# A change to a kernel

A Trainium2 kernel in Tile. Each change is traced through the code before it is run; then its result is given, and at the end why.

## The inputs

From the reference program:

~~~python
D_MODEL = 1024
BATCH = 1
SEQ = 2048
DEPTH = 1
N_HEADS = 16
HEAD_DIM = D_MODEL // N_HEADS
N_MIXERS = 2
CHUNK = 64
LEFT_CHUNKS = 8
BAND = (LEFT_CHUNKS + 1) * CHUNK
REL_CLIP = 128
N_REL = (CHUNK - 1) + REL_CLIP + 1
Q_BLOCK = 128
D_FF = int(math.ceil(D_MODEL * 8 / 3 / 256) * 256)
N_A_LAYERS = (DEPTH + N_MIXERS - 1) // N_MIXERS
RMS_EPS = 1e-6
kernel_name = "hybrid_chunkattn_stickbreak_trunk"
_drawn_inputs = setup_inputs
def setup_inputs(seed: int = 0) -> dict:
    key = jax.random.key(seed)
    ks = jax.random.split(key, 12)
    d, f = D_MODEL, D_FF
    nrm = lambda k, shape, fan: jax.random.normal(k, shape, jnp.float32) * (fan ** -0.5)
    gain = lambda k: 1.0 + 0.02 * jax.random.normal(k, (DEPTH, d), jnp.float32)
    return {
        "x": jax.random.normal(ks[0], (BATCH, SEQ, d), jnp.float32),
        "g_pre_mix": gain(ks[1]),
        "g_post_mix": gain(ks[2]),
        "w_qkv": nrm(ks[3], (DEPTH, d, 3 * d), d),
        "w_o": nrm(ks[4], (DEPTH, d, d), d),
        "rel_bias": 0.5 * jax.random.normal(ks[5], (N_A_LAYERS, N_HEADS, N_REL), jnp.float32),
        "g_pre_ffn": gain(ks[6]),
        "g_post_ffn": gain(ks[7]),
        "w_gate": nrm(ks[8], (DEPTH, d, f), d),
        "w_up": nrm(ks[9], (DEPTH, d, f), d),
        "w_down": nrm(ks[10], (DEPTH, f, d), f),
    }
def setup_inputs(seed=0):
    import zlib
    import numpy as np
    out = dict(_drawn_inputs(seed))
    spreads = {}
    factors = {'g_post_mix': 3.414, 'g_pre_ffn': 3.305, 'g_post_ffn': 4.957}
    for name, (base, spread) in spreads.items():
        noise = np.random.default_rng([zlib.crc32(name.encode()), seed]).standard_normal(out[name].shape)
        drawn = base * np.exp(spread * noise) if base else spread * noise
        out[name] = __import__('jax').numpy.asarray(drawn.astype(out[name].dtype))
    for name, factor in factors.items():
        out[name] = (out[name] * factor).astype(out[name].dtype)
    return out
~~~

## The kernel

This version passes the check below.

~~~python
from contextlib import ExitStack
import concourse.bass as bass
import concourse.tile as tile
from concourse import mybir
from concourse._compat import with_exitstack
from concourse.masks import make_identity
F32 = mybir.dt.float32
F32R = mybir.dt.float32r
AF = mybir.ActivationFunctionType
ALU = mybir.AluOpType
PSUM = bass.MemoryType.PSUM
DRAM = bass.MemoryType.DRAM
P = 128
D = 1024
SEQ = 2048
NH = 16
NPAIR = NH // 2
DFF = 2816
KT = D // P
HALF = 512
GROUP = 2 * HALF
NG = SEQ // GROUP
NF = DFF // P
LEFT = 4
N_REL = 192
EXT = 768
EPS = 1e-6
BIG = 1.0e38
C512 = 0.216
C256 = 0.110
QK_COST = 2 * KT * 3 * C512
V_COST = 4 * KT * 3 * C256
@with_exitstack
def trunk(
    ctx: ExitStack,
    tc: tile.TileContext,
    x: bass.AP,
    gains: bass.AP,
    w_a: bass.AP,
    w_o: bass.AP,
    rel_bias: bass.AP,
    w_gu: bass.AP,
    w_d: bass.AP,
    out: bass.AP,
):
    nc = tc.nc
    pe, act, dve, pool, sp = nc.tensor, nc.scalar, nc.vector, nc.gpsimd, nc.sync
    const = ctx.enter_context(tc.tile_pool(name="const", bufs=1))
    dram = ctx.enter_context(tc.tile_pool(name="dram", bufs=1, space=DRAM))
    wp = ctx.enter_context(tc.tile_pool(name="wp", bufs=2))
    hp = ctx.enter_context(tc.tile_pool(name="hp", bufs=2))
    xp = ctx.enter_context(tc.tile_pool(name="xp", bufs=2))
    ps = ctx.enter_context(tc.tile_pool(name="ps", bufs=2, space=PSUM))
    ident = const.tile([P, P], F32, name="ident")
    make_identity(nc, ident)
    neg_half = const.tile([P, 1], F32, name="neg_half")
    dve.memset(neg_half, -0.5)
    ones = const.tile([P, 1], F32, name="ones")
    dve.memset(ones, 1.0)
    gt = const.tile([P, 4, KT], F32, name="gt")
    sp.dma_start(gt, gains)
    PRE_MIX, POST_MIX, PRE_FFN, POST_FFN = range(4)
    x1_d = [dram.tile([P, KT, HALF], F32, name=f"x1_{i}") for i in range(2 * NG)]
    attn_d = [[dram.tile([P, HALF], F32, name=f"attn_{p}_{i}") for p in range(NPAIR)] for i in range(2 * NG)]
    khist_d = [[dram.tile([P, 2, HALF], F32, name=f"kh_{p}_{g}") for p in range(NPAIR)] for g in range(NG - 1)]
    vhist_d = [[dram.tile([P, 4, 256], F32, name=f"vh_{j}_{g}") for j in range(NPAIR // 2)] for g in range(NG - 1)]
    n_bounce = [0]
    ext_d = dram.tile([NH, EXT], F32, name="ext_d")
    with tc.tile_pool(name="extp", bufs=1) as extp:
        ext = extp.tile([NH, EXT], F32, name="ext")
        dve.memset(ext, 0.0)
        sp.dma_start(ext[:, 64 : 64 + N_REL], rel_bias)
        dve.tensor_copy(
            ext[:, 64 + N_REL :],
            ext[:, 63 + N_REL : 64 + N_REL].to_broadcast([NH, EXT - 64 - N_REL]),
        )
        sp.dma_start(ext_d, ext)
    plan = []
    for g in range(NG):
        plan += [w_a[n] for n in range(3 * NPAIR // 2)]
        plan += [w_o[c] for c in range(4)] * 2
    for g in range(NG):
        for c in range(NF // 2):
            plan += [w_gu[2 * c], w_gu[2 * c + 1], w_d[c]]
    ready = []
    def fetch():
        n = len(ready)
        if n == len(plan):
            return
        hi = wp.tile([P, 2048], F32R, tag="whi", name=f"whi_{n}")
        lo = wp.tile([P, 2048], F32R, tag="wlo", name=f"wlo_{n}")
        for c in range(2):
            s = slice(c * 1024, c * 1024 + 1024)
            raw = wp.tile([P, 1024], F32, tag="raw", name=f"raw_{n}_{c}", bufs=1)
            sp.dma_start(raw, plan[n][:, s])
            act.activation(hi[:, s], raw, AF.Copy)
            dve.tensor_tensor(lo[:, s], raw, hi[:, s].bitcast(F32), op=ALU.subtract)
        ready.append((hi, lo))
    taken = [0]
    def take(kk, ahead=True):
        n = taken[0]
        taken[0] += 1
        if len(ready) == n:
            fetch()
        if ahead:
            fetch()
        return tuple(w.rearrange("p (k c) -> p k c", k=kk) for w in ready[n])
    def products(pt, a_hi, a_lo, b_hi, b_lo, first, last):
        pe.matmul(pt, a_hi, b_hi, start=first, stop=False)
        pe.matmul(pt, a_hi, b_lo, start=False, stop=False)
        pe.matmul(pt, a_lo, b_hi, start=False, stop=last)
    def scratch(name):
        return xp.tile([P, 640], F32, tag="sc", name=name, bufs=4)
    def add_square(src, total, first, eng):
        if first:
            act.activation(total, src, AF.Square)
            return
        sq = scratch("sq")[:, :HALF]
        act.activation(sq, src, AF.Square)
        eng.tensor_tensor(total, total, sq, op=ALU.add)
    def rstd_rows(total, dst):
        pt = ps.tile([P, HALF], F32, tag="mm", name="pssq")
        for b in range(4):
            pe.matmul(pt[:, b : b + 1], total[:, b * P : b * P + P], ones, start=True, stop=True)
        m = const.tile([P, 4], F32, tag="ms", name="ms", bufs=2)
        dve.tensor_scalar(m, pt[:, 0:4], 1.0 / D, EPS, op0=ALU.mult, op1=ALU.add)
        r = const.tile([P, 4], F32, tag="rs", name="rs", bufs=2)
        pool.tensor_tensor(r, m, neg_half.to_broadcast([P, 4]), op=ALU.pow)
        d = dram.tile([4, P], F32, name=f"rstd_{n_bounce[0]}")
        n_bounce[0] += 1
        sp.dma_start(d.rearrange("b t -> t b"), r)
        e = d[0:1, 0:1]
        sp.dma_start(dst, bass.AP(tensor=e.tensor, offset=e.offset, ap=[[0, P], [1, HALF]]))
    class Prep:
        def __init__(self, src, gain):
            self.src, self.gain = src, gain
        def load(self, eng=None):
            t = xp.tile([P, 10 * HALF], F32, tag="big", name="prep", bufs=1)
            self.t = t.rearrange("p (k c) -> p k c", k=10)
            for k in range(KT):
                sp.dma_start(self.t[:, k, :], self.src[:, k, :])
                add_square(self.t[:, k, :], self.t[:, 8, :], k == 0, eng or pool)
        def rstd(self):
            rstd_rows(self.t[:, 8, :], self.t[:, 9, :])
        def write(self, name):
            ht = hp.tile([P, 2, KT, HALF], F32R, tag="ht", name=name)
            for k in range(KT):
                h = self.t[:, k, :]
                dve.scalar_tensor_tensor(
                    h, h, gt[:, self.gain, k : k + 1], self.t[:, 9, :], op0=ALU.mult, op1=ALU.mult
                )
                act.activation(ht[:, 0, k, :], h, AF.Copy)
                dve.tensor_tensor(ht[:, 1, k, :], h, ht[:, 0, k, :].bitcast(F32), op=ALU.subtract)
            return ht
    class Post:
        def __init__(self, y, nrm, gain, res, dst):
            self.y, self.gain, self.res, self.dst = y, gain, res, dst
            self.total = nrm
        def square(self, dt, src, eng=None):
            add_square(src, self.total, dt == 0, eng or pool)
        def rstd(self):
            rstd_rows(self.total, self.total)
        def write(self, eng=None):
            for dt in range(KT):
                y = self.y[dt]
                io = xp.tile([P, HALF], F32, tag="io", name="res", bufs=3)
                sp.dma_start(io, self.res[:, dt, :])
                dve.scalar_tensor_tensor(
                    y, y, gt[:, self.gain, dt : dt + 1], self.total, op0=ALU.mult, op1=ALU.mult
                )
                (eng or pool).tensor_tensor(io, io, y, op=ALU.add)
                sp.dma_start(self.dst[:, dt, :], io)
    heads = (slice(0, 64), slice(64, 128))
    phase = {}
    hts = {}
    ats = {}
    qs, ks, vs, bias = {}, {}, {}, {}
    def bias_tile(h):
        t = phase["ap"].tile([P, 640], F32, tag="bias", name=f"bias{h}", bufs=3)
        e = ext_d[h : h + 1, 0:1]
        sp.dma_start(t, bass.AP(tensor=e.tensor, offset=e.offset, ap=[[1, P], [1, 640]]))
        pool.memset(t[0:64, 0:64], -BIG)
        pool.memset(t[64:128, 576:640], -BIG)
        return t
    def v_job(g, s, j, whi, wlo):
        ap, ht = phase["ap"], hts[s]
        if s == 0 and g > 0:
            v = ap.tile([P, 4, 256], F32, tag="v", name=f"vh_{g}_{j}", bufs=5)
            sp.dma_start(v, vhist_d[g - 1][j])
            vs[g, -1, j] = v
        v = ap.tile([P, 4, 256], F32, tag="v", name=f"v_{g}_{s}_{j}", bufs=5)
        for t2 in range(2):
            pt = ps.tile([P, 2, 256], F32, tag="mm", name="pv_")
            for u in range(2):
                c = slice((2 * t2 + u) * P, (2 * t2 + u) * P + P)
                for k in range(KT):
                    products(
                        pt[:, u, :], ht[:, 0, k, c], ht[:, 1, k, c], whi[:, k, :], wlo[:, k, :],
                        k == 0, k == KT - 1,
                    )
                    yield 3 * C256
            act.activation(v[:, 2 * t2 : 2 * t2 + 2, :], pt, AF.Copy)
        vs[g, s, j] = v
        if s == 1 and g + 1 < NG:
            sp.dma_start(vhist_d[g][j], v)
    def qk_job(g, s, p, whi, wlo, middle=None, end=None):
        ap, ht = phase["ap"], hts[s]
        q = ap.tile([P, 3, HALF], F32R, tag="q", name=f"q_{g}_{s}_{p}", bufs=2)
        here = slice((s + 1) * HALF, (s + 2) * HALF)
        a, b = heads
        for which in range(2):
            pt = ps.tile([P, HALF], F32, tag="mm", name="pqk")
            c = slice(which * P, which * P + P)
            for k in range(KT):
                products(
                    pt, whi[:, k, c], wlo[:, k, c], ht[:, 0, k, :], ht[:, 1, k, :], k == 0, k == KT - 1
                )
                yield 3 * C512
                if which == 0 and k == KT // 2 and middle:
                    middle()
            if which == 0:
                act.activation(q[a, 0, :], pt[a, :], AF.Copy, scale=0.125)
                act.activation(q[b, 1, :], pt[b, :], AF.Copy, scale=0.125)
                for h, own in enumerate(heads):
                    dve.scalar_tensor_tensor(
                        q[own, 2, :], pt[own, :], 0.125, q[own, h, :].bitcast(F32),
                        op0=ALU.mult, op1=ALU.subtract,
                    )
                act.activation(q[b, 0, :], pt[a, :], AF.Copy, scale=0.125)
                act.activation(q[a, 1, :], pt[b, :], AF.Copy, scale=0.125)
            else:
                if end:
                    end()
                if s == 0:
                    kk = ap.tile([P, 2, 3 * HALF], F32R, tag="k", name=f"k_{g}_{p}", bufs=2)
                    ks[g, p] = kk
                    if g > 0:
                        sp.dma_start(kk[:, :, 0:HALF].bitcast(F32), khist_d[g - 1][p])
                kk = ks[g, p]
                for h, (own, other) in enumerate(((a, b), (b, a))):
                    act.activation(kk[own, h, here], pt[own, :], AF.Copy)
                    dve.tensor_tensor(
                        kk[other, h, here], pt[own, :], kk[own, h, here].bitcast(F32), op=ALU.subtract
                    )
        qs[g, s, p] = q
        if s == 1 and g + 1 < NG:
            sp.dma_start(khist_d[g][p], kk[:, :, here].bitcast(F32))
    class Attend:
        def __init__(self, g, s, p):
            self.g, self.s, self.p = g, s, p
            self.prev = (g, s) != (0, 0)
            self.sc = {}
            self.pT = None
        def blocks(self, ib):
            if not self.prev:
                return [(r, r) for r in range(ib + 1)]
            return [(r, 4 - ib + r if r <= ib else r - 1 - ib) for r in range(5)]
        def scores(self, ib):
            g, s, p = self.g, self.s, self.p
            ap = phase["ap"]
            if (g, p, "bias") not in bias:
                bias[g, p, "bias"] = [bias_tile(2 * p + h) for h in range(2)]
            q, kk = qs[g, s, p], ks[g, p]
            cols = slice(ib * P, ib * P + P)
            if self.prev:
                n, k0 = 640, s * HALF + ib * P
                cuts = [(P, 512, 768), (768, 1024, 1408)]
            else:
                n, k0 = (ib + 1) * P, HALF
                cuts = [(0, n), (512, 512 + n)]
            st = phase["psa"].tile([P, 3 * HALF], F32, tag="S", name="st", bufs=1)
            for h in range(2):
                own = heads[h]
                c0 = cuts[h][0]
                for a, b in zip(cuts[h][:-1], cuts[h][1:]):
                    key = slice(k0 + a - c0, k0 + b - c0)
                    pe.matmul(st[:, a:b], q[:, h, cols], kk[:, h, key], start=True, stop=False)
                    pe.matmul(st[:, a:b], q[own, 2, cols], kk[own, h, key], start=False, stop=True)
                sc = scratch("sc")
                nmax = ap.tile([P, 1], F32, tag="nmax", name="nmax", bufs=4)
                rows = ap.tile([P, 2], F32, tag="rows", name="rows", bufs=4)
                t = bias[g, p, "bias"][h]
                rev = t[:, n - 1 :: -1] if n == 640 else t[:, 0:n][:, ::-1]
                dve.tensor_tensor_reduce(
                    out=sc[:, :n], in0=st[:, c0 : c0 + n], in1=rev, scale=-1.0, scalar=3.0e38,
                    op0=ALU.add, op1=ALU.min, accum_out=nmax,
                )
                act.activation(
                    sc[:, :n], sc[:, :n], AF.Exp, bias=nmax, scale=-1.0, accum_out=rows[:, 0:1]
                )
                dve.reciprocal(rows[:, 1:2], rows[:, 0:1])
                pool.tensor_scalar(
                    sc[:, :n], sc[:, :n], rows[:, 1:2], 1.0, op0=ALU.mult, op1=ALU.mult
                )
                self.sc[ib, h] = sc
        def transposed(self, ib, fill):
            if self.pT is None:
                t = xp.tile([P, 10 * HALF], F32, tag="big", name="pT", bufs=1)
                self.pT = t.rearrange("p (h r q) -> p h r q", h=2, r=5)
            cols = slice(ib * P, ib * P + P)
            sc = [self.sc.pop((ib, h)) for h in range(2)]
            blocks = self.blocks(ib)
            for h in range(2):
                part = blocks[:4]
                tt = phase["psa"].tile([P, 4, P], F32, tag="tt", name="tt", bufs=2)
                for u, (r, b) in enumerate(part):
                    pe.transpose(tt[:, u, :], sc[h][:, b * P : b * P + P], ident)
                dst = self.pT[:, h, 0 : len(part), cols]
                if h == 0:
                    dve.tensor_copy(dst, tt[:, : len(part), :])
                else:
                    act.activation(dst, tt[:, : len(part), :], AF.Copy)
            fill()
            if self.prev:
                r, b = blocks[4]
                tt = phase["psa"].tile([P, 4, P], F32, tag="tt", name="tt", bufs=2)
                for h in range(2):
                    pe.transpose(tt[:, h, :], sc[h][:, b * P : b * P + P], ident)
                dve.tensor_copy(self.pT[:, :, 4, cols], tt[:, 0:2, :])
        def output(self):
            g, s, p = self.g, self.s, self.p
            j = p // 2
            cur = vs[g, s, j]
            before = (vs[g, 0, j] if s else vs.get((g, -1, j))) if self.prev else None
            terms = [(0, cur, 0, 0, HALF)]
            for r in range(1, 5 if self.prev else 4):
                if self.prev:
                    terms.append((r, before, r - 1, 0, r * P))
                if r < 4:
                    terms.append((r, cur, r, r * P, HALF))
            po = phase["psa"].tile([P, HALF], F32, tag="po", name="po", bufs=1)
            for n, (r, v, kb, c0, c1) in enumerate(terms):
                for h in range(2):
                    c = (p % 2) * P + h * 64
                    pe.matmul(
                        po[heads[h], c0:c1], v[:, kb, c : c + 64], self.pT[:, h, r, c0:c1],
                        start=n == 0, stop=n == len(terms) - 1,
                    )
            if p < NPAIR - 1:
                ot = xp.tile([P, HALF], F32, tag="io", name="ot", bufs=3)
                dve.tensor_copy(ot, po)
                sp.dma_start(attn_d[2 * g + s][p], ot)
            else:
                at = ats[g, s]
                act.activation(at[:, 0, p, :], po, AF.Copy)
                dve.tensor_tensor(at[:, 1, p, :], po, at[:, 0, p, :].bitcast(F32), op=ALU.subtract)
            said.add(("pv", g, s, p))
    def gather(g, s):
        at = hp.tile([P, 2, KT, HALF], F32R, tag="ht", name=f"at_{g}_{s}")
        for p in range(NPAIR - 1):
            a = xp.tile([P, HALF], F32, tag="io", name="al", bufs=3)
            sp.dma_start(a, attn_d[2 * g + s][p])
            act.activation(at[:, 0, p, :], a, AF.Copy)
            dve.tensor_tensor(at[:, 1, p, :], a, at[:, 0, p, :].bitcast(F32), op=ALU.subtract)
        ats[g, s] = at
    def o_half(g, s, at_step):
        while (g, s) not in ats:
            yield None
        at = ats[g, s]
        ap = phase["ap"]
        if s == 0:
            ys = [ap.tile([P, 2, HALF], F32, tag="v", name=f"y_{c}", bufs=5) for c in range(5)]
            y = [ys[n // 2][:, n % 2, :] for n in range(10)]
        else:
            ys = [
                ap.tile([P, 6 * HALF], F32, tag="k", name=f"y_{c}", bufs=2).rearrange("p (k c) -> p k c", k=6)
                for c in range(2)
            ]
            y = [ys[n // 6][:, n % 6, :] for n in range(10)]
        i = 2 * g + s
        post = Post(y[:KT], y[8], POST_MIX, x[i], x1_d[i])
        for dt in range(KT):
            if dt % 2 == 0:
                whi, wlo = take(KT)
            if dt in at_step:
                at_step[dt]()
            pt = ps.tile([P, HALF], F32, tag="mm", name="py")
            c = slice((dt % 2) * P, (dt % 2) * P + P)
            for k in range(KT):
                while k == KT - 1 and ("pv", g, s, NPAIR - 1) not in said:
                    yield None
                products(
                    pt, whi[:, k, c], wlo[:, k, c], at[:, 0, k, :], at[:, 1, k, :], k == 0, k == KT - 1
                )
                yield 3 * C512
            act.activation(y[dt], pt, AF.Copy)
            post.square(dt, pt)
        posts[g, s] = post
    def gate_up(f, s, whi, wlo, middle=None, end=None):
        pts = []
        for which in range(2):
            pt = ps.tile([P, HALF], F32, tag="mm", name="pgu")
            c = slice(which * P, which * P + P)
            for k in range(KT):
                products(
                    pt, whi[:, k, c], wlo[:, k, c], hts[s][:, 0, k, :], hts[s][:, 1, k, :],
                    k == 0, k == KT - 1,
                )
                yield 3 * C512
                if which == 0 and k == KT // 2 and middle:
                    middle()
            pts.append(pt)
        if end:
            end()
        fp = phase["fp"]
        if f % 2 == 0 and s == 0:
            phase["a_hi"] = fp.tile([P, 2, GROUP], F32R, tag="ahi", name=f"ahi_{f}", bufs=2)
            phase["a_lo"] = fp.tile([P, 2, GROUP], F32R, tag="alo", name=f"alo_{f}", bufs=2)
        a_hi, a_lo = phase["a_hi"], phase["a_lo"]
        a = scratch("a")[:, :HALF]
        act.activation(a, pts[0], AF.Silu)
        dve.tensor_tensor(a, a, pts[1], op=ALU.mult)
        cols = slice(s * HALF, s * HALF + HALF)
        act.activation(a_hi[:, f % 2, cols], a, AF.Copy)
        dve.tensor_tensor(a_lo[:, f % 2, cols], a, a_hi[:, f % 2, cols].bitcast(F32), op=ALU.subtract)
    def down(c, whi, wlo, accs, posts=None, at_step=None):
        a_hi, a_lo = phase["a_hi"], phase["a_lo"]
        for n in range(2 * KT):
            s, dt = (n // KT, n % KT) if posts else (n % 2, n // 2)
            if at_step and n in at_step:
                at_step[n]()
            cols = slice(s * HALF, s * HALF + HALF)
            d = slice(dt * P, dt * P + P)
            pt = phase["psf"].tile([P, HALF], F32, tag="pd", name="pd", bufs=6)
            for k in range(2):
                products(
                    pt, whi[:, k, d], wlo[:, k, d], a_hi[:, k, cols], a_lo[:, k, cols], k == 0, k == 1
                )
            yield 6 * C512
            acc = accs[dt][:, cols]
            if c == 0:
                dve.tensor_copy(acc, pt)
            else:
                dve.tensor_tensor(acc, pt, acc, op=ALU.add)
            if posts:
                posts[s].square(dt, acc, dve)
    def run(*steps):
        def go():
            for f in steps:
                f()
        return go
    def dense():
        preps = [Prep(x[s], PRE_MIX) for s in range(2)]
        preps[0].load(dve)
        fetch()
        preps[0].rstd()
        hts[0] = preps[0].write("h_0_0")
        preps[1].load(dve)
        def write(n, name):
            def go():
                hts[n] = preps[n].write(name)
            return go
        for g in range(NG):
            for p in range(NPAIR):
                qw = take(KT, ahead=p > 0)
                if p == 0:
                    vw = take(KT, ahead=False)
                    steps = (preps[1].rstd,), (write(1, f"h_{g}_1"),)
                    if g > 0:
                        last = posts[g - 1, 1]
                        steps = (last.rstd, preps[1].rstd), (last.write, write(1, f"h_{g}_1"))
                    yield from qk_job(g, 0, 0, *qw, middle=run(*steps[0]), end=run(*steps[1]))
                    said.add(("qk", g, 0, 0))
                    yield from v_job(g, 0, 0, *vw)
                    yield from qk_job(g, 1, 0, *qw)
                    said.add(("qk", g, 1, 0))
                    fetch()
                    yield from v_job(g, 1, 0, *vw)
                    continue
                for s in range(2):
                    yield from qk_job(g, s, p, *qw)
                    said.add(("qk", g, s, p))
                if p % 2 == 0:
                    vw = take(KT)
                    for s in range(2):
                        yield from v_job(g, s, p // 2, *vw)
            yield from o_half(g, 0, {})
            n = 2 * (g + 1)
            preps = (
                [Prep(x[n + s], PRE_MIX) for s in range(2)]
                if g + 1 < NG
                else [Prep(x1_d[s], PRE_FFN) for s in range(2)]
            )
            yield from o_half(
                g, 1,
                {
                    1: posts[g, 0].rstd, 2: posts[g, 0].write, 3: preps[0].load, 5: preps[0].rstd,
                    6: write(0, f"h_{g + 1}_0"), 7: preps[1].load,
                },
            )
        for g in range(NG):
            accs = None
            for c in range(NF // 2):
                last = c == NF // 2 - 1
                for f in (2 * c, 2 * c + 1):
                    w = take(KT)
                    hooks = [{}, {}]
                    if f == 0 and g == 0:
                        post = posts[NG - 1, 1]
                        hooks[0] = dict(
                            middle=run(post.rstd, preps[1].rstd),
                            end=run(post.write, write(1, "h2_0_1"), close_attention),
                        )
                    elif f == 0:
                        post = posts["f", g - 1, 1]
                        hooks[0] = dict(middle=post.rstd, end=run(post.write))
                    elif g + 1 < NG and f == NF - 2:
                        preps = [Prep(x1_d[2 * (g + 1) + s], PRE_FFN) for s in range(2)]
                        hooks[0] = dict(middle=preps[0].load)
                        hooks[1] = dict(end=preps[0].rstd)
                    elif g + 1 < NG and f == NF - 1:
                        hooks[0] = dict(end=write(0, f"h2_{g + 1}_0"))
                        hooks[1] = dict(end=preps[1].load)
                    for s in range(2):
                        yield from gate_up(f, s, *w, **hooks[s])
                if accs is None:
                    accs = [
                        phase["fp"].tile([P, GROUP], F32, tag=f"acc{dt}", name=f"acc_{g}_{dt}", bufs=1)
                        for dt in range(KT)
                    ]
                w = take(2)
                if not last:
                    yield from down(c, *w, accs)
                    continue
                mine = []
                for s in range(2):
                    nrm = phase["fp"].tile([P, HALF], F32, tag="nrm", name=f"nrm_{g}_{s}", bufs=2)
                    cols = slice(s * HALF, s * HALF + HALF)
                    mine.append(
                        Post(
                            [a[:, cols] for a in accs], nrm,
                            POST_FFN, x1_d[2 * g + s], out[2 * g + s],
                        )
                    )
                    posts["f", g, s] = mine[-1]
                steps = {10: mine[0].rstd, 12: mine[0].write}
                if g + 1 < NG:
                    steps[6] = preps[1].rstd
                    steps[8] = write(1, f"h2_{g + 1}_1")
                yield from down(c, *w, accs, mine, steps)
        end = posts["f", NG - 1, 1]
        end.rstd()
        end.write(dve)
    def open_ffn():
        phase["fp"] = stack_f.enter_context(tc.tile_pool(name="fp", bufs=2))
        phase["psf"] = stack_f.enter_context(tc.tile_pool(name="psf", bufs=2, space=PSUM))
    def close_attention():
        stack_a.close()
        open_ffn()
    said = set()
    posts = {}
    stack_a, stack_f = ExitStack(), ExitStack()
    ctx.enter_context(tc.manual_schedule(engines={mybir.EngineType.PE}))
    phase["ap"] = stack_a.enter_context(tc.tile_pool(name="ap", bufs=2))
    phase["psa"] = stack_a.enter_context(tc.tile_pool(name="psa", bufs=2, space=PSUM))
    work = dense()
    spent = [0.0]
    owed = [0.0]
    def fill(t):
        owed[0] += t
        while owed[0] > 0:
            c = next(work)
            if c is None:
                owed[0] = 0.0
                return
            spent[0] += c
            owed[0] -= c
    def until(key):
        while key not in said:
            c = next(work)
            assert c is not None, key
            spent[0] += c
            owed[0] -= c
    for g in range(NG):
        until(("qk", g, 0, 0))
        spent[0] = owed[0] = 0.0
        jobs = [Attend(g, i % 2, i // 2) for i in range(2 * NPAIR)]
        due, total = [], 0.0
        for p in range(NPAIR):
            seq = []
            if p == 0:
                seq = [("v", 0), ("qk", 1), ("v", 1)]
            else:
                seq = [("qk", 0), ("qk", 1)] + ([("v", 0), ("v", 1)] if p % 2 == 0 else [])
            for kind, s in seq:
                total += QK_COST if kind == "qk" else V_COST
                i = 2 * p + s
                due.append((4 * i - 1.4 if kind == "qk" else 4 * i + 4, total))
        slots = 8 * NPAIR
        for t in range(-1, slots):
            left = [(c - spent[0]) / max(d - t, 0.5) for d, c in due if c > spent[0]]
            rate = max(left + [3.8])
            if t + 1 < slots:
                job = jobs[(t + 1) // 4]
                until(("qk", g, job.s, job.p))
                job.scores((t + 1) % 4)
            fill(0.25 * rate)
            if t > 0 and t % 4 == 0:
                jobs[t // 4 - 1].output()
                i = t // 4 - 1
                fill(0.2 * rate)
            else:
                fill(0.2 * rate)
            if t >= 0:
                jobs[t // 4].transposed(t % 4, lambda: fill(0.15 * rate))
            fill(0.4 * rate)
            for s in range(2):
                if (g, s) not in ats and ("qk", g, s, NPAIR - 1) in said and ("pv", g, s, NPAIR - 2) in said:
                    gather(g, s)
        fill(2.0)
        jobs[-1].output()
    for c in work:
        pass
    stack_f.close()
_INS = ["x", "gains", "w_a", "w_o", "rel_bias", "w_gu", "w_d"]
def _layout(inputs):
    import numpy as np
    a = {k: np.asarray(v) for k, v in inputs.items()}
    def rows(w):
        return np.transpose(w.reshape(-1, P, w.shape[1]), (1, 0, 2))
    wqkv, wo, wg, wu, wd = (rows(a[n][0]) for n in ("w_qkv", "w_o", "w_gate", "w_up", "w_down"))
    slabs = []
    for p in range(NPAIR):
        slabs.append(
            np.concatenate([wqkv[:, :, P * p : P * p + P], wqkv[:, :, D + P * p : D + P * p + P]], axis=2)
        )
        if p % 2 == 0:
            c = 2 * D + P * p
            slabs.append(wqkv[:, :, c : c + 256])
    gu = [
        np.concatenate([wg[:, :, P * f : P * f + P], wu[:, :, P * f : P * f + P]], axis=2) for f in range(NF)
    ]
    gains = np.stack([a[n][0] for n in ("g_pre_mix", "g_post_mix", "g_pre_ffn", "g_post_ffn")])
    return {
        "x": np.transpose(a["x"].reshape(SEQ // HALF, HALF, KT, P), (0, 3, 2, 1)),
        "gains": np.transpose(gains.reshape(4, KT, P), (2, 0, 1)),
        "w_a": np.stack([s.reshape(P, 2048) for s in slabs]),
        "w_o": np.stack([wo[:, :, 256 * c : 256 * c + 256].reshape(P, 2048) for c in range(4)]),
        "rel_bias": a["rel_bias"].reshape(NH, N_REL),
        "w_gu": np.stack([s.reshape(P, 2048) for s in gu]),
        "w_d": np.stack([wd[:, 2 * c : 2 * c + 2, :].reshape(P, 2048) for c in range(NF // 2)]),
    }
def kernel(**inputs):
    import numpy as np
    import concourse.bacc as bacc
    from concourse.bass_utils import run_bass_kernel_spmd
    nc = bacc.Bacc("TRN2", target_bir_lowering=False, num_devices=1)
    arrays, args = {}, []
    laid = _layout(inputs)
    for name in _INS:
        v = np.ascontiguousarray(laid[name])
        arrays[f"in_{name}"] = v
        args.append(nc.dram_tensor(f"in_{name}", v.shape, mybir.dt.from_np(v.dtype), kind="ExternalInput").ap())
    out = nc.dram_tensor("out_dram", (SEQ // HALF, P, KT, HALF), F32, kind="ExternalOutput").ap()
    with tile.TileContext(nc) as tc:
        trunk(tc, *args, out)
    r = run_bass_kernel_spmd(nc, [arrays], core_ids=[0])
    y = r.results[0]["out_dram"]
    return np.ascontiguousarray(np.transpose(y, (0, 3, 2, 1))).reshape(1, SEQ, D)
~~~

## The check

Each version is built for the chip and then run in the instruction-level simulator with its race detector on. The run must end, and the outputs must be finite and agree with the reference within bounds. A version can fail by a data race, a semaphore race, a deadlock, NaN or inf, wrong values, a read of memory that it has not written, or a refusal by the build. The simulator fills memory that was never written with NaN and refuses most reads of bytes that still belong to an earlier tile. Tile gives a tile its slot at its first write; tiles of one tag take their slots in the order in which the code first writes them, while other ready work may be reordered; a deadlock over slots is found when the kernel is built.

## Change 1, to the kernel above

~~~diff
--- before.py
+++ after.py
@@ -119,11 +119,12 @@
         act.activation(sq, src, AF.Square)
         eng.tensor_tensor(total, total, sq, op=ALU.add)
     def rstd_rows(total, dst):
-        pt = ps.tile([P, HALF], F32, tag="mm", name="pssq")
+        pt = ps.tile([P, 4, P], F32, tag="mm", name="pssq")
         for b in range(4):
-            pe.matmul(pt[:, b : b + 1], total[:, b * P : b * P + P], ones, start=True, stop=True)
+            pe.transpose(pt[:, b, :], total[:, b * P : b * P + P], ident)
         m = const.tile([P, 4], F32, tag="ms", name="ms", bufs=2)
-        dve.tensor_scalar(m, pt[:, 0:4], 1.0 / D, EPS, op0=ALU.mult, op1=ALU.add)
+        dve.reduce_sum(m, pt, axis=mybir.AxisListType.X)
+        dve.tensor_scalar(m, m, 1.0 / D, EPS, op0=ALU.mult, op1=ALU.add)
         r = const.tile([P, 4], F32, tag="rs", name="rs", bufs=2)
         pool.tensor_tensor(r, m, neg_half.to_broadcast([P, 4]), op=ALU.pow)
         d = dram.tile([4, P], F32, name=f"rstd_{n_bounce[0]}")
@@ -276,6 +277,8 @@
                     key = slice(k0 + a - c0, k0 + b - c0)
                     pe.matmul(st[:, a:b], q[:, h, cols], kk[:, h, key], start=True, stop=False)
                     pe.matmul(st[:, a:b], q[own, 2, cols], kk[own, h, key], start=False, stop=True)
+            for h in range(2):
+                c0 = cuts[h][0]
                 sc = scratch("sc")
                 nmax = ap.tile([P, 1], F32, tag="nmax", name="nmax", bufs=4)
                 rows = ap.tile([P, 2], F32, tag="rows", name="rows", bufs=4)
~~~

### Trace

1. The diff, hunk by hunk.
   - Hunk 1, `rstd_rows`: `pt` (pool `ps`, tag `mm`, bufs 2) goes from `[P, HALF]` to `[P, 4, P]`. Four fp32 PE transposes with `ident` replace four matmuls against `ones`. A new `dve.reduce_sum` writes `m` (tag `ms`), and `tensor_scalar` then runs in place on `m`.
   - Hunk 2, `scores`: the `h` loop is split. All matmuls into `st` (tag `S`, three banks) come first, then the softmax steps. `c0` is recomputed, while `own` and `key` are not.

2. PSUM space. 4 × 128 × 4 B = 2048 B per partition, one bank, equal to 512 × 4 B before. Attention: `mm` 2 + `S` 3 + `tt` 2 + `po` 1 = 8 banks. FFN: `mm` 2 + `pd` 6 = 8. Both totals are unchanged, and SBUF gains nothing.

3. Operand legality. `total` is `self.t[:, 8, :]` (F32 `big`), `y[8]` (F32 `v` tile) or `nrm` (F32). For `s == 1`, `y` comes from `ap.tile([P, 6 * HALF], F32, tag="k", ...)`, which is also F32. `ident` and `pt` are F32. The Trainium skill (PSUM) states that a transpose writes its input dtype uncast, so fp32 lands in fp32. The input is in SBUF and the output in PSUM, 128 × 128, as TensorE requires. `ident` is written by `make_identity(nc, ident)` before the first `rstd`.

4. Do four transposes in one bank damage each other? b = 0 writes bytes 0–511, b = 1 writes 512–1023, b = 3 writes 1536–2047. The same page says that `first_mm` clears bits and not data, and that four transposes packed in one bank with that flag are fine because nothing accumulates. All 512 columns on all 128 partitions are written before the reduce reads them. The flag chosen inside `pe.transpose` is not printed. The `mm` slots hold bits left set by `products`, so overwriting rests on the transpose starting its own group.

5. Values. Before: `pt[t, b] = Σ_p total[p, b·128 + t]`. After: `pt[t, b, p] = total[p, b·128 + t]`, and `axis=X` is the innermost axis p of size 128. The result is `m[t, b]`, shape `[P, 4]`, the same sum in the same layout. Token 300 is b = 2, t = 44, so `m[44, 2]`. It goes to `d[2, 44]` through `d.rearrange("b t -> t b")`, offset 300, which the broadcast read `[1, HALF]` places in column 300. `total` is fully written by `add_square` with `first` true at k = 0. The accumulation output is fp32, so no low precision enters.

6. The new DVE pair. `reduce_sum` has a single PSUM input. `tensor_scalar(m, m, ...)` reads what the previous DVE instruction wrote. The Trainium skill (VectorE) warns that such a same-engine read-after-write needs a semaphore. Both accesses name tile `m`, and Tile derives the wait from that tile's access history. The overlap is exact, with the same elements in and out. `pool.tensor_tensor(r, m, ...)` depends on the last write to `m`.

7. Slots of `mm`. Could the longer chain close a cycle? The number and order of `mm` tiles are the same. In `qk_job(0, 0, 0)` the `middle` hook runs with `pqk` holding one slot, and `pssq` takes the other. Its release needs only `reduce_sum`, which depends on the four transposes and on a free `ms` slot. With g = 1 the hook runs two `rstd` calls. The second `pssq` waits for the first reduce, which needs nothing later on PE. `ms` has bufs 2 and is freed by the Pool `pow`, one allocation per call as before.

8. Hunk 2, banks of `st`. With `prev`, h = 0 writes columns 128–512 (bank 0) and 512–768 (bank 1). h = 1 writes 768–1024 (bank 1) and 1024–1408 (bank 2). Does the `start=True` at 768 spoil h = 0's columns 512–768, now still unread? That group ended with `stop=True` earlier in PE program order, and the clear touches bits only. The data stays readable, and no later matmul accumulates there before the next `st`. Without `prev`, ib = 0 gives columns 0–128 and 512–640, and ib = 3 gives 0–512 and 512–1024: separate banks.

9. Second loop. `c0 = cuts[h][0]` gives 128 and 768 (or 0 and 512), so reads span 128–768 and 768–1408, exactly the written columns. The body uses `t`, `rev`, `n`, `c0`, `sc`, `nmax` and `rows`. The stale `own` appears nowhere in it. The DVE reads now follow all PE writes to `st` as read-after-write on that tile, so bank 1 is never shared in time. No instruction was removed. The PE order and the `sc`, `nmax` and `rows` allocation order are unchanged, because no `fill` runs inside `scores`. h = 1's matmuls lose their wait on h = 0's read, which removes an edge and cannot create a cycle.

10. Weighing. No fault follows from the printed lines. The riskiest new access is h = 0's read of bank 1 after h = 1's `start=True`, closed by the earlier `stop=True` matmul on `st[:, a:b]` with disjoint `cuts`. Next comes the in-place `tensor_scalar(m, m, ...)`, ordered through tile `m`. The version is expected to pass.

Verdict before the run: it passes the check (chance of passing: 88 in 100).

### Result

The version failed with a data race.

~~~text
PsumBankConflict: PSUM bank conflict (core 0): PE WRITE(st_677) and the earlier PE WRITE(st_677) both use PSUM bank 3, partitions 0-31, and nothing orders them: the earlier instruction is PE instruction #256 and engine PE is only synchronized with PE instructions through #228. PSUM collision: two Tensor Engine matmuls from different row tiles (stationary operands at SBUF partitions 0 and 64, tiling mode 64x128) write the same PSUM bank quadrant (partitions 0-127 and 0-127) without ordering. The PE array runs different row tiles of one tiling mode concurrently; on trn2 this is NRT error 1004 (PSUM_COLLISION) at 4 or more fp32 columns per matmul and silently wrong sums at 1-2 columns.
Prior Instruction I-681 :  PE Matmult out=[dt.float32@st_677_set+512:[[1536, 128], [1, 256]]] in=[dt.float32r@k_0_0_364_set+896:[[3072, 64], [1, 256]], dt.float32r@q_0_1_0_523_set+1024:[[1536, 64], [1, 128]]] start_tensor_calc=False stop_tensor_calc=True tile_size=(64, 128) tile_position=(0, 0) 
Current Instruction I-683 :  PE Matmult out=[dt.float32@st_677_set+768:[[1536, 128], [1, 256]]] in=[dt.float32r@k_0_0_364_set+198656:[[3072, 64], [1, 256]], dt.float32r@q_0_1_0_523_set+99328:[[1536, 64], [1, 128]]] start_tensor_calc=False stop_tensor_calc=True tile_size=(64, 128) tile_position=(64, 0) 
~~~

## Trying a fix

The message names two PE writes to `st_677`. I-681 is head 0's low-part matmul, columns 512 to 768, row tile (0, 0); I-683 is head 1's, columns 768 to 1024, row tile (64, 0). This is `Attend.scores` with `prev` set, and both ranges lie in the middle bank of `st`. Step 8 cleared the accumulation bits but relied on PE program order, which does not separate two row tiles. Before hunk 2, head 0's `dve.tensor_tensor_reduce` read that bank between them, so head 1's write waited for it. The split loop removed that wait. A repair must keep it for the shared bank alone. Two 640-column heads cannot avoid sharing three 512-column banks, and all eight banks are taken. Head 1's piece in the third bank may stay early, as may the non-`prev` pieces.

~~~diff
--- before.py
+++ after.py
@@ -271,13 +271,17 @@
                 cuts = [(0, n), (512, 512 + n)]
             st = phase["psa"].tile([P, 3 * HALF], F32, tag="S", name="st", bufs=1)
+            def score(h, a, b):
+                own, c0 = heads[h], cuts[h][0]
+                key = slice(k0 + a - c0, k0 + b - c0)
+                pe.matmul(st[:, a:b], q[:, h, cols], kk[:, h, key], start=True, stop=False)
+                pe.matmul(st[:, a:b], q[own, 2, cols], kk[own, h, key], start=False, stop=True)
             for h in range(2):
-                own = heads[h]
-                c0 = cuts[h][0]
                 for a, b in zip(cuts[h][:-1], cuts[h][1:]):
-                    key = slice(k0 + a - c0, k0 + b - c0)
-                    pe.matmul(st[:, a:b], q[:, h, cols], kk[:, h, key], start=True, stop=False)
-                    pe.matmul(st[:, a:b], q[own, 2, cols], kk[own, h, key], start=False, stop=True)
+                    if a != 768:
+                        score(h, a, b)
             for h in range(2):
                 c0 = cuts[h][0]
+                if c0 == 768:
+                    score(h, 768, 1024)
                 sc = scratch("sc")
                 nmax = ap.tile([P, 1], F32, tag="nmax", name="nmax", bufs=4)
~~~

Head 1's write of 768 to 1024 now follows head 0's DVE read of 128 to 768 in the code. Both touch the middle bank, so the write waits for the read, which waited for head 0's matmuls. The early write of 1024 to 1408 uses a bank head 0 never touches. No matmul or tile is added or lost, and PSUM stays at eight banks. The wait existed before the change, so no new cycle is expected; a later hidden fault remains the main risk. Chance of passing: 90 in 100.

The patched version passed the check.

The pass confirms that a wait on the middle bank cures the fault; the patched version was not run on a chip. Head 1's columns 768 to 1024 again wait for head 0's read, so that part of the split is given up. "A repair must keep it for the shared bank alone" is too strong: a common row tile for both low-part matmuls would also satisfy the rule, though it needs another layout of the operands. Hunk 1 passed together with this patch, not alone.

## Why change 1 failed

The rule that decides the case is in the message and in the Trainium skill (PSUM), which agree: matmuls from different row tiles of one tiling mode must not write one bank × quadrant without synchronisation, even at disjoint columns.

By the message, matmuls of different row tiles that do overlap at 4 or more fp32 columns raise error 1004 on trn2 (not run).

The trace in hindsight. Step 8 found the shared bank but tested only the written-bits, resting on "earlier in PE program order". It never looked at the operands' start partitions: `heads = (slice(0, 64), slice(64, 128))` with `q[own, 2, cols]` and `kk[own, h, key]` gives row tiles 0 and 64.

Step 9 noticed the lost wait: "h = 1's matmuls lose their wait on h = 0's read, which removes an edge and cannot create a cycle". It asked only about deadlock, not what else that wait ordered. Its claim "bank 1 is never shared in time" concerns DVE against PE, and gives the detector no order between the two row tiles. Step 10 therefore weighed the wrong access, the read after `start=True` and not the two writes, and its "No fault follows from the printed lines" is false.

The runs showed no second fault.

To carry over. When two matmul groups write one bank, and above all when a change takes away a wait between them, as by moving a PSUM read, list the start partitions of every matmul with fewer than 128 contraction rows that writes the shared bank. Different row tiles of one tiling mode that write the same quadrant of the bank need a real wait or an explicit drain between them, separate banks or a common row tile.
